# A change to a kernel

A Trainium2 kernel in Tile. Each change is traced through the code before it is run; then its result is given, and at the end why.

## The inputs

From the reference program:

~~~python
D_MODEL = 2048
BATCH = 1
SEQ = 256
DEPTH = 1
N_META = 16
POOL_WIDTH = D_MODEL
POOL_WINDOWS = (2, 4, 8, 16)
N_POOL_GROUPS = len(POOL_WINDOWS)
POOL_GROUP = POOL_WIDTH // N_POOL_GROUPS
CONV_WIDTH = D_MODEL
CONV_K = 3
N_BRANCHES = 2
FFN_HIDDEN = ((8 * D_MODEL // 3 + 255) // 256) * 256
IN_PROJ_WIDTH = POOL_WIDTH + 3 * CONV_WIDTH + N_BRANCHES * D_MODEL
EPS = 1e-6
kernel_name = "hybrid_pool_shortconv_gated_block"
_drawn_inputs = setup_inputs
def setup_inputs(seed: int = 0) -> dict:
    key = jax.random.key(seed)
    ks = jax.random.split(key, 16)
    f32 = jnp.float32
    nrm = lambda k, shape, scale: jax.random.normal(k, shape, f32) * scale
    return {
        "x": nrm(ks[0], (BATCH, SEQ, D_MODEL), 1.0),
        "meta_tokens": nrm(ks[1], (N_META, D_MODEL), 1.0),
        "norm_mix_g": 1.0 + nrm(ks[2], (D_MODEL,), 0.02),
        "w_in": nrm(ks[3], (D_MODEL, IN_PROJ_WIDTH), D_MODEL ** -0.5),
        "b_gate": nrm(ks[4], (N_BRANCHES * D_MODEL,), 0.02),
        "pool_w": nrm(ks[5], (N_POOL_GROUPS, POOL_GROUP, POOL_GROUP), POOL_GROUP ** -0.5),
        "pool_scale": 1.0 + nrm(ks[6], (POOL_WIDTH,), 0.02),
        "conv_w": nrm(ks[7], (CONV_K, CONV_WIDTH), CONV_K ** -0.5),
        "conv_out_w": nrm(ks[8], (CONV_WIDTH, D_MODEL), CONV_WIDTH ** -0.5),
        "w_o": nrm(ks[9], (D_MODEL, D_MODEL), D_MODEL ** -0.5),
        "norm_ffn_g": 1.0 + nrm(ks[10], (D_MODEL,), 0.02),
        "w_gate_up": nrm(ks[11], (D_MODEL, 2 * FFN_HIDDEN), D_MODEL ** -0.5),
        "w_down": nrm(ks[12], (FFN_HIDDEN, D_MODEL), FFN_HIDDEN ** -0.5),
        "norm_final_g": 1.0 + nrm(ks[13], (D_MODEL,), 0.02),
    }
def setup_inputs(seed=0):
    import zlib
    import numpy as np
    out = dict(_drawn_inputs(seed))
    spreads = {}
    factors = {'norm_mix_g': 2.862,
     'b_gate': 8.0,
     'pool_scale': 26.689,
     'norm_ffn_g': 14.405,
     'norm_final_g': 7.683}
    for name, (base, spread) in spreads.items():
        noise = np.random.default_rng([zlib.crc32(name.encode()), seed]).standard_normal(out[name].shape)
        drawn = base * np.exp(spread * noise) if base else spread * noise
        out[name] = __import__('jax').numpy.asarray(drawn.astype(out[name].dtype))
    for name, factor in factors.items():
        out[name] = (out[name] * factor).astype(out[name].dtype)
    return out
~~~

## The kernel

This version passes the check below. Lines that stand in the diff are not repeated here, as marked.

~~~python
from contextlib import ExitStack
import concourse.bass as bass
import concourse.tile as tile
from concourse import mybir
from concourse._compat import with_exitstack
from concourse.masks import make_identity
F32 = mybir.dt.float32
F32R = mybir.dt.float32r
AF = mybir.ActivationFunctionType
ALU = mybir.AluOpType
PSUM = bass.MemoryType.PSUM
P = 128
D = 2048
KT = D // P
NMETA = 16
SEQ = 256
T = NMETA + SEQ
HALO = 2
NH = SEQ + HALO
WINDOWS = (2, 4, 8, 16)
GT = KT // len(WINDOWS)
FF = 5632
FT = FF // P
EPS = 1e-6
CH = 8
HEAD = CH // 2
RAWS = 5
RING = 3
BW = 4
BC = BW * P
NC = D // BC
NB = SEQ // P
FC = FF // BC
# ... lines 34 to 40 stand in the diff
def block_kernel(ctx: ExitStack, tc: tile.TileContext, xT, xn, gfin, consts, spread, weights, out):
    nc = tc.nc
    one = ctx.enter_context(tc.tile_pool(name="one", bufs=1))
    apool = ctx.enter_context(tc.tile_pool(name="apool", bufs=1))
    wraw = ctx.enter_context(tc.tile_pool(name="wraw", bufs=RAWS))
    whi = ctx.enter_context(tc.tile_pool(name="whi", bufs=RING))
# ... lines 47 to 53 stand in the diff
    cst = one.tile([P, CPAD], F32, name="cst")
    xall = one.tile([P, KT, T], F32, name="xall", tag="stream")
    ones = one.tile([P, P], F32, name="ones")
    ident = one.tile([P, P], F32, name="ident")
    nc.scalar.dma_start(out=cst[:, :NCONST], in_=consts)
    nc.vector.memset(ones, 1.0)
    def col(base, j):
        return cst[:, base + j : base + j + 1]
    state = {"tile": 0, "loaded": 0, "cut": 0, "ready": 0, "bank": 0}
    def bank(tag=None):
        if tag is None:
            tag = "qc"[state["bank"] % 2]
            state["bank"] += 1
        return ps.tile([P, 512], F32, name="acc", tag=tag, bufs=4)
    def ring(name, n=SEQ):
        return tmp.tile([P, n], F32, name=name, tag="ring", bufs=10)
    def keep(name, slot):
        return tmp.tile([P, NH], F32, name=name, tag=f"keep{slot}")
    dummy = bank()
    for _ in range(WARM):
        nc.tensor.matmul(out=dummy[:, :P], lhsT=ones, rhs=ones, start=True, stop=True)
    make_identity(nc, ident)
    raws = {}
    n_chunks = weights.shape[0]
    def load(c, eng=None, parts=1):
        raw = wraw.tile([P, CH * P], F32, name="raw")
        step = CH * P // parts
        for s in range(0, CH * P, step):
# ... lines 82 to 94 stand in the diff
    def split_weights(j, parts=1):
        kind, c = jobs[j]
        if kind == 1:
            raw = raws.pop(c)
            hi, lo = part(j)
            step = CH * P // parts
            for s in range(0, CH * P, step):
                q = slice(s, s + step)
                cut(hi[:, q], lo[:, q], raw[:, q])
            splits[j] = hi, lo
        else:
            r0, r1_ = raws.pop(c), raws.pop(c + 1)
            b12, b11, b22, b21 = r0[:, :BC], r0[:, BC:], r1_[:, :BC], r1_[:, BC:]
            ta = sums.tile([P, 2 * BC], F32, name="ta")
            td = sums.tile([P, 2 * BC], F32, name="td")
            (ah, al), (bh, bl), (ch, cl), (dh, dl) = [part(j) for _ in range(4)]
            nc.vector.tensor_tensor(out=ta[:, :BC], in0=b11, in1=b12, op=ALU.add)
            cut(bh[:, :BC], bl[:, :BC], b11)
            nc.vector.tensor_tensor(out=ta[:, BC:], in0=b12, in1=b22, op=ALU.add)
            nc.vector.tensor_tensor(out=td[:, :BC], in0=ta[:, :BC], in1=b22, op=ALU.add)
            nc.vector.tensor_tensor(out=td[:, BC:], in0=td[:, :BC], in1=b21, op=ALU.add)
            cut(ah, al, ta)
            cut(dh, dl, td)
            cut(ch, cl, r1_)
            splits[j] = {"b11": (bh[:, :BC], bl[:, :BC]),
                         "t1": (ah[:, :BC], al[:, :BC]), "t3": (ah[:, BC:], al[:, BC:]),
                         "t2": (dh[:, :BC], dl[:, :BC]), "t4": (dh[:, BC:], dl[:, BC:]),
                         "b22": (ch[:, :BC], cl[:, :BC]), "b21": (ch[:, BC:], cl[:, BC:])}
        state["ready"] = j + 1
        state["cut"] = c + (1 if kind == 1 else 2)
    def advance(j):
        held_tiles[:] = [h for h in held_tiles if h[0] >= j]
        splits.pop(j - 1, None)
        while True:
            while state["loaded"] < min(state["cut"] + RAWS, n_chunks):
# ... lines 130 to 136 stand in the diff
        c, i = divmod(state["tile"], CH)
        if i == 0:
            advance(c)
        state["tile"] += 1
        hi, lo = splits[c]
        return hi[:, i * P : (i + 1) * P], lo[:, i * P : (i + 1) * P]
    def next_block():
        c, i = divmod(state["tile"], CH)
        assert i % BW == 0
        if i == 0:
            advance(c)
        state["tile"] += BW
        hi, lo = splits[c]
        return hi[:, i * P : (i + BW) * P], lo[:, i * P : (i + BW) * P]
    def mm_rows(p, a, b, block, first, last):
        hi, lo = block
        t = slice(a.shape[-1] - SEQ + b * P, a.shape[-1] - SEQ + (b + 1) * P)
        nc.tensor.matmul(out=p, lhsT=a[:, 0, t], rhs=hi, start=first, stop=False)
        nc.tensor.matmul(out=p, lhsT=a[:, 0, t], rhs=lo, start=False, stop=False)
        nc.tensor.matmul(out=p, lhsT=a[:, 1, t], rhs=hi, start=False, stop=last)
    def rows(acts):
        ps_ = [bank() for _ in range(NB)]
        for k, a in enumerate(acts):
            blk = next_block()
            for b in range(NB):
                mm_rows(ps_[b], a, b, blk, k == 0, k == len(acts) - 1)
        return ps_
    def mm_pair(p, a, off, first, last):
        hi, lo = next_tile()
        nc.tensor.matmul(out=p, lhsT=hi, rhs=a[:, :, off : off + SEQ], start=first, stop=False)
        nc.tensor.matmul(out=p[:, :SEQ], lhsT=lo, rhs=a[:, 0, off : off + SEQ], start=False, stop=last)
    def mm_flat(p, a, off, n, first, last):
        hi, lo = next_tile()
        p = p[:, :n]
        nc.tensor.matmul(out=p, lhsT=hi, rhs=a[:, 0, off : off + n], start=first, stop=False)
        nc.tensor.matmul(out=p, lhsT=hi, rhs=a[:, 1, off : off + n], start=False, stop=False)
        nc.tensor.matmul(out=p, lhsT=lo, rhs=a[:, 0, off : off + n], start=False, stop=last)
    def pair(rhs, off=0):
        p = bank()
        for i, a in enumerate(rhs):
            mm_pair(p, a, off, i == 0, i == len(rhs) - 1)
        return p
    def flat(rhs, off, n):
        p = bank()
        for i, a in enumerate(rhs):
            mm_flat(p, a, off, n, i == 0, i == len(rhs) - 1)
        return p
    def join(p):
        b = ring("b")
        nc.scalar.copy(out=b, in_=p[:, SEQ : 2 * SEQ])
        t = ring("t")
        nc.vector.tensor_tensor(out=t, in0=p[:, :SEQ], in1=b, op=ALU.add)
        return t
    def binary(o, a, b, op=ALU.mult):
        nc.vector.tensor_tensor(out=o, in0=a, in1=b, op=op)
        return o
    def split(dst, src, scale=None):
        n = src.shape[-1]
        hi, lo = dst[:, 0, :n], dst[:, 1, :n]
        if scale is None:
            nc.scalar.copy(out=hi, in_=src)
            nc.vector.tensor_tensor(out=lo, in0=src, in1=hi, op=ALU.subtract)
        else:
# ... lines 200 to 211 stand in the diff
    def turn(src, make, tag=None):
        for j in range(0, BW, 2):
            p = bank(tag)
            for i in range(2):
                for b in range(NB):
# ... lines 217 to 244 stand in the diff
            nc.scalar.activation(out=acc, in_=src, func=AF.Square)
            return
        sq = ring("sq", src.shape[-1])
        nc.scalar.activation(out=sq, in_=src, func=AF.Square)
        binary(acc, acc, sq, ALU.add)
    def rsqrt(r, ms, sd, y, y2, m2):
        nc.scalar.activation(out=sd, in_=ms, func=AF.Sqrt)
        nc.vector.reciprocal(out=y, in_=sd)
        nc.vector.tensor_tensor(out=y2, in0=y, in1=y, op=ALU.mult)
        nc.vector.scalar_tensor_tensor(out=m2, in0=ms, scalar=-0.5, in1=y2, op0=ALU.mult, op1=ALU.mult)
        nc.vector.scalar_tensor_tensor(out=r, in0=m2, scalar=1.5, in1=y, op0=ALU.add, op1=ALU.mult)
    def mean(o, p):
        nc.vector.tensor_scalar(out=o, in0=p, scalar1=1.0 / D, scalar2=EPS, op0=ALU.mult, op1=ALU.add)
    def rstd(acc, n, name):
        tot = bank()
# ... lines 260 to 270 stand in the diff
    for c in range(KT * HEAD // CH):
        k0 = c * CH // HEAD
        k1 = k0 + CH // HEAD
        parts = 2 if c == 0 else 1
        if c == 0:
            for k in range(k0, k1):
                nc.sync.dma_start(out=xall[:, k : k + 1, :], in_=xT[:, k : k + 1, :])
        else:
            nc.sync.dma_start(out=xall[:, k0:k1, :], in_=xT[:, k0:k1, :])
        load(c, nc.scalar if c == 0 else None, parts)
        state["loaded"] = c + 1
    for c in range(KT * HEAD // CH):
        k0 = c * CH // HEAD
        k1 = k0 + CH // HEAD
        xsp += [wide(xall[:, k, :], col(C_GMIX, k)) for k in range(k0, k1)]
        held_tiles.clear()
        split_weights(c, 2 if c == 0 else 1)
        for k in range(k0, k1):
            for m in range(HEAD):
                cc, i = divmod(state["tile"], CH)
                state["tile"] += 1
                hi, lo = splits[cc]
                hi, lo = hi[:, i * P : (i + 1) * P], lo[:, i * P : (i + 1) * P]
                p, a, f, last = heads[m][:, : SEQ + w0], xsp[k], NMETA - w0, k == KT - 1
                nc.tensor.matmul(out=p, lhsT=hi, rhs=a[:, 0, f:], start=k == 0, stop=False)
                nc.tensor.matmul(out=p, lhsT=hi, rhs=a[:, 1, f:], start=False, stop=False)
                nc.tensor.matmul(out=p, lhsT=lo, rhs=a[:, 0, f:], start=False, stop=last)
    acc1 = square_sum(T, "acc1")
    for k in range(KT):
        add_square(acc1, xall[:, k, :], k == 0)
    pooled = []
    def pool(j, p, r):
        w = WINDOWS[j // GT]
        n = SEQ + w
        u = binary(ring("u", n), p[:, :n], r[:, T - n :])
        s, lo, d = u, 0, 1
        while d < w:
            nxt = ring("win", n)
            nc.vector.tensor_tensor(out=nxt[:, lo + d :], in0=s[:, lo + d :], in1=s[:, lo : n - d], op=ALU.add)
            s, lo, d = nxt, lo + d, 2 * d
        pl = ring("pl")
        nc.vector.scalar_tensor_tensor(out=pl, in0=s[:, w:], scalar=1.0 / w, in1=u[:, w:],
                                       op0=ALU.mult, op1=ALU.subtract)
        pooled.append(narrow(pl, "a"))
    w = WINDOWS[HEAD // GT]
    p = flat(xsp, NMETA - w, SEQ + w)
    r1 = rstd(acc1, T, "r1")
    for j in range(HEAD):
        pool(j, heads[j], r1)
    pool(HEAD, p, r1)
# ... lines 321 to 332 stand in the diff
            o = ring("c1") if i == 1 else keep("cv", 1)[:, :SEQ]
# ... lines 334 to 402 stand in the diff
        j = state["job"]
        advance(j)
        state["job"] += 1
        return splits[j]
    def mm3(p, a, w, first, last):
        (ah, al), (wh, wl) = a, w
# ... lines 409 to 415 stand in the diff
        banks = {**plain, **prods}
        count = {k: 0 for k in banks}
        n_s = sum(s for _, s in plan)
        total = {k: n_s for k in prods}
        total.update({k: 2 * (len(plan) - n_s) + (n_s if k != "22" else -2 * held) for k in plain})
        def add(key, a, w):
            count[key] += 1
            mm3(banks[key], a, w, count[key] == 1, count[key] == total[key])
        def plain_step(f, k, w, keys):
            for key in keys:
                b, c = int(key[0]), int(key[1]) - 1
                add(key, f[f"a{b}{k + 1}"], [x[:, c * BC : (c + 1) * BC] for x in w])
        extra, kept = None, []
        for i, (m, s) in enumerate(plan):
            if m in late:
                late.pop(m)()
            if s:
                w = take()
                for key, a, b in UNIT:
                    add(key, forms[m][a], w[b])
            else:
                for k in range(2):
                    w = take()
                    if i < len(plan) - held:
                        plain_step(forms[m], k, w, ("11", "12", "21", "22"))
# ... lines 441 to 447 stand in the diff
                binary(e["12"], prods["p5"], e["12"], ALU.subtract)
# ... lines 449 to 457 stand in the diff
        for key in plain:
            b, cb = int(key[0]) - 1, 2 * g + int(key[1]) - 1
            h = hn[:, b, cb * BC : (cb + 1) * BC]
            binary(h, h, e[key], ALU.add)
        for key in plain:
            b, cb = int(key[0]) - 1, 2 * g + int(key[1]) - 1
            h = hn[:, b, cb * BC : (cb + 1) * BC]
            binary(h, plain[key], h, ALU.add)
            junk = tmr.tile([P, BC], F32, name="junk", tag="row", bufs=2)
            nc.scalar.activation(out=junk, in_=h, func=AF.Square, accum_out=sq2[:, b, cb : cb + 1])
        if g == 0:
            for b in range(NB):
                ms, s, sd = [st2[:, b, i : i + 1] for i in range(3)]
                binary(ms, sq2[:, b, 0:1], sq2[:, b, 1:2], ALU.add)
                mean(sd, ms)
                nc.scalar.activation(out=sd, in_=sd, func=AF.Sqrt)
                nc.vector.reciprocal(out=s, in_=sd)
    h_rows_of(2)
    h_rows_of(NC - 1)
    for b in range(NB):
        ms, s, sd, rest, r, y, y2, m2, sq = [st2[:, b, i : i + 1] for i in range(9)]
        binary(ms, ms, sq2[:, b, 2:3], ALU.add)
        binary(ms, ms, sq2[:, b, 3:4], ALU.add)
        mean(ms, ms)
        rsqrt(r, ms, sq, y, y2, m2)
        binary(rest, s, sd)
        nc.vector.tensor_scalar(out=rest, in0=rest, scalar1=-1.0, scalar2=2.0, op0=ALU.mult, op1=ALU.add)
        binary(rest, rest, sd)
        binary(rest, rest, r)
    a_rows = {}
    def turn_a(c, af, m0):
        def make(m, p):
            af[m0 + m] = pair_forms(p, lambda shape: slot(next(order), shape, F32R), m0 + m < 2)
        order = af["order"]
        turn(a_rows.pop(c), make, "q")
    def gate_up(c, late):
        plain, e, _, _ = group(hf, late)
        rest = [st2[:, b, 3:4] for b in range(NB)]
        out_ = []
        for b in range(NB):
            g, u = e[f"{b + 1}1"], e[f"{b + 1}2"]
            binary(g, plain[f"{b + 1}1"], g, ALU.add)
            sg = tmr.tile([P, BC], F32, name="sg", tag="row", bufs=2)
            nc.scalar.activation(out=sg, in_=g, func=AF.Sigmoid, scale=rest[b])
            binary(u, plain[f"{b + 1}2"], u, ALU.add)
            nc.vector.scalar_tensor_tensor(out=g, in0=g, scalar=rest[b], in1=sg, op0=ALU.mult, op1=ALU.mult)
            nc.vector.scalar_tensor_tensor(out=g, in0=u, scalar=rest[b], in1=g, op0=ALU.mult, op1=ALU.mult)
            out_.append(g)
        a_rows[c] = out_
    c = 0
    tail = {}
    for ci, n in enumerate(CHUNKS):
        af = {"order": iter(["a"] * slots["a"])}
        for i in range(n):
            late = {}
            if c == 0:
                late[KT // 2 - 4] = lambda: turn_h(NC - 2, "q")
                late[KT // 2 - 2] = lambda: turn_h(NC - 1, "q")
            elif i > 0:
                late[KT // 2 - 3] = lambda c=c, i=i: turn_a(c - 1, af, 2 * (i - 1))
            gate_up(c, late)
# ... lines 519 to 530 stand in the diff
        def square(b, i, q):
            nc.scalar.activation(out=junk[:, : q.stop - q.start], in_=hn[:, b, q], func=AF.Square,
                                 accum_out=sq[:, b, i : i + 1])
# ... lines 534 to 540 stand in the diff
                binary(base, sq[:, b, 0:1], part_, ALU.add)
                mean(base, base)
            elif i > 1:
                nc.vector.scalar_tensor_tensor(out=base if i < NC else ms, in0=part_, scalar=1.0 / D, in1=base,
                                               op0=ALU.mult, op1=ALU.add)
        def finish(b, between=lambda: None):
            ms, sd, y, y2, m2, r = [st[:, b, i : i + 1] for i in range(1, 7)]
# ... lines 548 to 554 stand in the diff
                    nc.vector.tensor_scalar(out=o, in0=o, scalar1=r, scalar2=None, op0=ALU.mult)
                (nc.sync if n_ < 2 else nc.scalar).dma_start(
                    out=out[b * P : (b + 1) * P, n_ * BC : (n_ + 1) * BC], in_=o)
        for g in range(NC // 2):
            late = {2 * n - 2: lambda: turn_a(c - 1, af, 2 * (n - 1))} if g == 0 else {}
            ends = last and g == NC // 2 - 1
            plain, e, kept, step = group(af, late, HELD if ends else 0)
            keys = [f"{b + 1}{i + 1}" for b in range(NB) for i in range(2)]
            for key in keys:
                b, cb = int(key[0]) - 1, 2 * g + int(key[1]) - 1
                h = hn[:, b, cb * BC : (cb + 1) * BC]
                binary(h, h, e[key], ALU.add)
            for key in keys:
                b, cb = int(key[0]) - 1, 2 * g + int(key[1]) - 1
                h = hn[:, b, cb * BC : (cb + 1) * BC]
                if ends and key == "22":
                    binary(h, plain[key], h, ALU.add)
                    lots = [slice(i * BC // 2, (i + 1) * BC // 2) for i in range(2)]
                    where = [slice(cb * BC + q.start, cb * BC + q.stop) for q in lots]
                    for i, q in enumerate(lots):
                        p = bank("q")[:, : BC // 2]
                        for n_, (f, k, w) in enumerate(kept):
                            mm3(p, f[f"a2{k + 1}"], [x[:, BC + q.start : BC + q.stop] for x in w], n_ == 0,
                                n_ == len(kept) - 1)
                        binary(h[:, q], p, h[:, q], ALU.add)
                        square(b, cb + i, where[i])
                    weigh(b, where[0])
                    gather(b, cb)
                    gather(b, cb + 1)
                    finish(b, lambda: weigh(b, where[1]))
                    continue
                for f, k, w in kept:
                    step(f, k, w, (key,))
                binary(h, plain[key], h, ALU.add)
                if last:
                    i, q = NC if cb == NC - 1 else cb, slice(cb * BC, (cb + 1) * BC)
                    square(b, i, q)
                    weigh(b, q)
                    gather(b, i)
                    if i == NC:
                        finish(b)
# ... lines 596 to 603 stand in the diff
def tiles_of(w):
# ... lines 605 to 616 stand in the diff
            at = (0, 3) if c + i == 0 else (1, 4) if (n - i) % 2 else (0, 3, 6)
            yield "up", c + i, 0, plan_of(KT // 2, at)
        for g in range(NC // 2):
            yield "down", c, g, plan_of(2 * n, (0,) if c + n == FC and g == 1 else (0, 3))
        c += n
def job_list(n_chunks):
    tail = [s for *_, plan in groups() for _, s in plan]
    c = n_chunks - 2 * len(tail)
    jobs = [(1, i) for i in range(c)]
    for s in tail:
        jobs += [(4, c)] if s else [(1, c), (1, c + 1)]
        c += 2
    return jobs
def by_rows(t):
    m, k = t.shape[:2]
    return t.reshape(m // BW, BW, k, P, P).transpose(0, 2, 1, 3, 4)
def stream_of(w_in, pool_w, conv_out_w, w_o, w_gate_up, w_down):
    import numpy as np
    wi = tiles_of(w_in)
# ... lines 636 to 651 stand in the diff
                rows += blocks[::-1] if s else blocks
    total = sum(r.size for r in rows) // (P * P)
    out = np.empty((total // CH, P, CH, P), wi.dtype)
    flat, i = out.transpose(0, 2, 1, 3), 0
    for r in rows:
        for t in r.reshape(-1, P, P):
            flat[i // CH, i % CH] = t
            i += 1
    return out.reshape(total // CH, P, CH * P)
def kernel(x, meta_tokens, norm_mix_g, w_in, b_gate, pool_w, pool_scale, conv_w, conv_out_w, w_o,
           norm_ffn_g, w_gate_up, w_down, norm_final_g):
    import numpy as np
    import concourse.bacc as bacc
    from concourse.bass_utils import run_bass_kernel_spmd
    def cols(v):
        return np.asarray(v).reshape(-1, P).T
    seq = np.concatenate([np.asarray(meta_tokens), np.asarray(x)[0]], axis=0)
    arrays = {
        "xT": np.ascontiguousarray(seq.reshape(T, KT, P).transpose(2, 1, 0)),
        "xn": np.ascontiguousarray(np.asarray(x)[0].reshape(NB, P, D).transpose(1, 0, 2)),
        "gfin": np.ascontiguousarray(np.broadcast_to(np.asarray(norm_final_g), (P, D))),
        "consts": np.ascontiguousarray(np.concatenate(
            [cols(v) for v in (norm_mix_g, conv_w, norm_ffn_g)], axis=1)),
        "spread": np.ascontiguousarray(np.broadcast_to(
# ... lines 676 to 682 stand in the diff
    with tile.TileContext(nc) as tc:
        block_kernel(tc, *args)
    r = run_bass_kernel_spmd(nc, [arrays], core_ids=[0])
    return r.results[0]["out"].reshape(1, SEQ, D)
~~~

## The check

Each version is built for the chip and then run in the instruction-level simulator with its race detector on. The run must end, and the outputs must be finite and agree with the reference within bounds. A version can fail by a data race, a semaphore race, a deadlock, NaN or inf, wrong values, a read of memory that it has not written, or a refusal by the build. The simulator fills memory that was never written with NaN and refuses most reads of bytes that still belong to an earlier tile. Tile gives a tile its slot at its first write; tiles of one tag take their slots in the order in which the code first writes them, while other ready work may be reordered; a deadlock over slots is found when the kernel is built. The race detector takes semaphore waits and drains, with what follows from them, as order. Queue order serves between TensorE's matmuls and transposes, except in the row-tile case below; on another engine it does not order a compute instruction's write after an earlier compute instruction's read, whatever the distance. It also counts as data races, when nothing orders them, two engines on one PSUM bank and 32-partition quadrant, reads included; two matmuls from different row tiles of one tiling mode into one bank and quadrant; and two Pool instructions in which different Q7 cores both read or both write the same 16 partitions, the cores being counted from each operand's start partition. A wait on an engine's compute instruction covers its earlier compute instructions. Most reads of SBUF or PSUM bytes last written under another tensor's name are refused, padding included.

## Change 1, to the kernel above

~~~diff
--- before.py
+++ after.py
@@ -34,7 +34,7 @@
 C_GMIX, C_CONV, C_GFFN = 0, 16, 64
 NCONST = 80
 CPAD = 96
-SPAD = 38
+SPAD = 60
 TPAD = 320
 T0 = TPAD - T
 @with_exitstack
@@ -47,7 +47,7 @@
     wlo = ctx.enter_context(tc.tile_pool(name="wlo", bufs=RING))
     ps = ctx.enter_context(tc.tile_pool(name="ps", bufs=4, space=PSUM))
     scope = ExitStack()
-    bpool = scope.enter_context(tc.tile_pool(name="bpool", bufs=KT))
+    bpool = scope.enter_context(tc.tile_pool(name="bpool", bufs=KT - 2 * MIXED))
     spool = scope.enter_context(tc.tile_pool(name="spool", bufs=KT))
     early = ExitStack()
     tmp = early.enter_context(tc.tile_pool(name="tmp", bufs=1))
@@ -82,13 +82,13 @@
             (eng or nc.sync).dma_start(out=raw[:, s : s + step], in_=weights[c, :, s : s + step])
         raws[c] = raw
     jobs, held_tiles, splits = job_list(n_chunks), [], {}
-    homes = [(whi, wlo)]
+    homes = [whi], [wlo]
     def part(j):
-        used = [sum(1 for _, h in held_tiles if h == i) for i in range(len(homes))]
+        used = [sum(1 for _, h in held_tiles if h == i) for i in range(len(homes[0]))]
         i = used.index(min(used))
         assert used[i] < RING
         held_tiles.append((j, i))
-        return (homes[i][0].tile([P, CH * P], F32R, name="hi"), homes[i][1].tile([P, CH * P], F32R, name="lo"))
+        return [home[i].tile([P, CH * P], F32R, name=n) for home, n in zip(homes, ("hi", "lo"))]
     def cut(hi, lo, raw):
         nc.scalar.copy(out=hi, in_=raw)
         nc.vector.tensor_tensor(out=lo, in0=raw, in1=hi, op=ALU.subtract)
@@ -130,7 +130,7 @@
                 load(state["loaded"])
                 state["loaded"] += 1
             r = state["ready"]
-            if r == len(jobs) or len(held_tiles) + jobs[r][0] > RING * len(homes):
+            if r == len(jobs) or len(held_tiles) + jobs[r][0] > RING * len(homes[0]):
                 return
             split_weights(r)
     def next_tile():
@@ -200,12 +200,14 @@
             nc.scalar.activation(out=hi, in_=src, func=AF.Copy, scale=scale)
             nc.vector.scalar_tensor_tensor(out=lo, in0=src, scalar=scale, in1=hi, op0=ALU.mult, op1=ALU.subtract)
         return dst[:, :, :n]
-    def wide(src, scale):
-        return split(spool.tile([P, 2, TPAD], F32R, name="xp")[:, :, T0:], src, scale)
+    def wide(src, scale=None):
+        return split(spool.tile([P, 2, TPAD], F32R, name="xp", tag="xp")[:, :, T0:], src, scale)
     slots = {"a": 20, "x": 8}
     def slot(tag, shape, dt=F32):
         if tag == "b":
-            return bpool.tile(shape, dt, name="zact")
+            return bpool.tile(shape, dt, name="zact", tag="b")
+        if tag == "s":
+            return spool.tile(shape, dt, name="hp", tag="xp")
         return apool.tile(shape, dt, name="act", tag=tag, bufs=slots[tag])
     def narrow(src, tag):
         return split(slot(tag, [P, 2, SEQ], F32R), src)
@@ -217,28 +219,29 @@
                     q = i * SEQ + b * P
                     nc.tensor.transpose(out=p[:, q : q + P], in_=src[b][:, (j + i) * P : (j + i + 1) * P], identity=ident)
             make(j // 2, p)
+    def forms_of(*t):
+        return {f"a{b + 1}{i + 1}": tuple(t[i][:, h, t[i].shape[-1] - SEQ + b * P :][:, :P] for h in range(2))
+                for i in range(2) for b in range(NB)}
     def pair_forms(p, tile_of, strassen, g=(None, None)):
         if not strassen:
             t = [split(tile_of([P, 2, SEQ]), p[:, i * SEQ : (i + 1) * SEQ], g[i]) for i in range(2)]
-            return {f"a{b + 1}{i + 1}": (t[i][:, 0, b * P : (b + 1) * P], t[i][:, 1, b * P : (b + 1) * P])
-                    for i in range(2) for b in range(NB)}
-        f = tmr.tile([P, 8, P], F32, name="f", tag="f", bufs=1)
-        pv = p.rearrange("p (i b t) -> p i b t", i=2, b=NB)
-        for i, dst in enumerate((f[:, 0:8:7, :], f[:, 1:3, :])):
-            if g[i] is None:
-                nc.scalar.copy(out=dst, in_=pv[:, i])
-            else:
-                nc.scalar.activation(out=dst, in_=pv[:, i], func=AF.Copy, scale=g[i])
-        binary(f[:, 3], f[:, 7], f[:, 2], ALU.subtract)
-        binary(f[:, 5], f[:, 0], f[:, 7], ALU.subtract)
-        binary(f[:, 4], f[:, 3], f[:, 0], ALU.subtract)
-        binary(f[:, 6], f[:, 1], f[:, 4], ALU.add)
+            return forms_of(*t)
+        f, d = [slot("x", [P, 4, P]) for _ in range(2)]
+        if g[0] is None:
+            nc.scalar.copy(out=f, in_=p)
+        else:
+            for i in range(2):
+                nc.scalar.activation(out=f[:, 2 * i : 2 * i + 2, :], in_=p[:, i * SEQ : (i + 1) * SEQ], func=AF.Copy,
+                                     scale=g[i])
+        binary(d[:, 0], f[:, 1], f[:, 3], ALU.subtract)
+        binary(d[:, 2], f[:, 0], f[:, 1], ALU.subtract)
+        binary(d[:, 1], d[:, 0], f[:, 0], ALU.subtract)
+        binary(d[:, 3], f[:, 2], d[:, 1], ALU.add)
         forms = {}
-        for h in range(2):
+        for names, src in zip(FORMS, (f, d)):
             hi, lo = tile_of([P, 4, P]), tile_of([P, 4, P])
-            cut(hi, lo, f[:, 4 * h : 4 * h + 4, :])
-            for i in range(4):
-                forms[FORMS[4 * h + i]] = (hi[:, i, :], lo[:, i, :])
+            cut(hi, lo, src)
+            forms.update({n: (hi[:, i, :], lo[:, i, :]) for i, n in enumerate(names)})
         return forms
     def add_square(acc, src, first):
         if first:
@@ -260,11 +263,11 @@
         nc.tensor.matmul(out=tot[:, :n], lhsT=ones, rhs=acc, start=True, stop=True)
         ms = ring("ms", n)
         mean(ms, tot[:, :n])
-        r = one.tile([P, n], F32, name=name)
+        r = tmp.tile([P, n], F32, name=name)
         rsqrt(r, ms, ring("sd", n), ring("y", n), ring("y2", n), ring("m2", n))
         return r
     def square_sum(n, name):
-        return one.tile([P, n], F32, name=name, tag="ssq")
+        return tmp.tile([P, n], F32, name=name, tag="ssq")
     xsp = []
     heads = [bank() for _ in range(HEAD)]
     w0 = WINDOWS[0]
@@ -321,12 +324,29 @@
     for j in range(HEAD + 1, KT):
         w = WINDOWS[j // GT]
         pool(j, flat(xsp, NMETA - w, SEQ + w), r1)
-    rh, rs = r1[:, T - NH :], r1[:, NMETA:]
-    zs = []
+    for k in range(KT):
+        x = xall[:, k, :]
+        nc.vector.scalar_tensor_tensor(out=x, in0=x, scalar=col(C_GMIX, k), in1=r1, op0=ALU.mult, op1=ALU.mult)
+    xsp = [wide(xall[:, k, :]) for k in range(KT)]
+    yp = {}
+    for c in range(NC):
+        sp = slot("b", [P, BC])
+        nc.gpsimd.dma_start(out=sp, in_=spread[:, 2, c * BC : (c + 1) * BC])
+        for b, p in enumerate(rows(pooled[c * GT : (c + 1) * GT])):
+            yp[b, c] = binary(slot("a", [P, BC]), p, sp)
+    xf, zf = [], []
+    for m in range(KT // 2):
+        if m < MIXED:
+            xm = slot("x", [P, BC])
+            for i in range(2):
+                nc.scalar.copy(out=xm[:, i * SEQ : (i + 1) * SEQ], in_=xall[:, 2 * m + i, NMETA:])
+            xf.append(pair_forms(xm, lambda shape: slot("ax"[m % 2], shape, F32R), True))
+        else:
+            xf.append(forms_of(*xsp[2 * m : 2 * m + 2]))
     for j in range(KT):
-        gc = binary(keep("gc", 0), flat(xsp, NMETA - HALO, NH)[:, :NH], rh)
-        v = binary(ring("v", NH), flat(xsp, NMETA - HALO, NH)[:, :NH], rh)
-        q = binary(ring("q", NH), gc, v)
+        gc = keep("gc", 0)
+        nc.scalar.copy(out=gc, in_=flat(xsp, NMETA - HALO, NH)[:, :NH])
+        q = binary(ring("q", NH), flat(xsp, NMETA - HALO, NH)[:, :NH], gc)
         y = ring("c0")
         nc.scalar.activation(out=y, in_=q[:, :SEQ], func=AF.Copy, scale=col(C_CONV, j))
         for i in (1, 2):
@@ -334,69 +354,24 @@
             nc.vector.scalar_tensor_tensor(out=o, in0=q[:, i : i + SEQ], scalar=col(C_CONV + i * KT, j), in1=y,
                                            op0=ALU.mult, op1=ALU.add)
             y = o
-        g = binary(ring("g"), join(pair(xsp, NMETA)), rs)
-        zs.append(narrow(binary(ring("z"), g, y), "b"))
-    r1p = one.tile([P, NB], F32, name="r1p")
-    p = bank()
-    for b in range(NB):
-        t = slice(NMETA + b * P, NMETA + (b + 1) * P)
-        nc.tensor.transpose(out=p[:, b * P : (b + 1) * P], in_=r1[:, t], identity=ident)
-    for b in range(NB):
-        nc.vector.tensor_copy(out=r1p[:, b : b + 1], in_=p[:, b * P : b * P + 1])
+        g = join(pair(xsp, NMETA))
+        if j % 2 == 0:
+            zm = slot("x", [P, BC])
+        binary(zm[:, j % 2 * SEQ : (j % 2 + 1) * SEQ], g, y)
+        if j % 2:
+            united = j // 2 < MIXED
+            zf.append(pair_forms(zm, lambda shape: slot("a" if united else "b", shape, F32R), united))
     early.close()
+    for homes_, n in zip(homes, ("whi2", "wlo2")):
+        homes_.append(scope.enter_context(tc.tile_pool(name=n, bufs=RING)))
+    sums = scope.enter_context(tc.tile_pool(name="sums", bufs=1))
     tmr = scope.enter_context(tc.tile_pool(name="tmr", bufs=1))
     sf, s_rows = {}, {}
     def turn_s(c, tag=None):
         def make(m, p):
             m += 2 * c
-            sf[m] = pair_forms(p, lambda shape: slot("a", shape, F32R), m < 2)
+            sf[m] = pair_forms(p, lambda shape: slot("a", shape, F32R), m // 2 == NC // 2)
         turn(s_rows.pop(c), make, tag)
-    def gates(bias):
-        gs = []
-        for b, p in enumerate(rows(xsp)):
-            g = slot("x", [P, BC])
-            nc.vector.scalar_tensor_tensor(out=g, in0=p, scalar=r1p[:, b : b + 1], in1=bias, op0=ALU.mult, op1=ALU.add)
-            nc.scalar.activation(out=g, in_=g, func=AF.Sigmoid)
-            gs.append(g)
-        return gs
-    for c in range(NC):
-        sp = tmr.tile([P, 3, BC], F32, name="sp", tag="sp", bufs=1)
-        nc.gpsimd.dma_start(out=sp, in_=spread[:, :, c * BC : (c + 1) * BC])
-        ga = gates(sp[:, 0, :])
-        for g in ga:
-            binary(g, g, sp[:, 2, :])
-        if c > 0:
-            turn_s(c - 1)
-        gb = gates(sp[:, 1, :])
-        for b, p in enumerate(rows(pooled[c * GT : (c + 1) * GT])):
-            binary(ga[b], p, ga[b])
-        for b, p in enumerate(rows(zs)):
-            binary(gb[b], p, gb[b])
-            binary(gb[b], gb[b], ga[b], ALU.add)
-        s_rows[c] = gb
-    scope.close()
-    homes.append(tuple(scope.enter_context(tc.tile_pool(name=n, bufs=RING)) for n in ("whi2", "wlo2")))
-    sums = scope.enter_context(tc.tile_pool(name="sums", bufs=1))
-    tmr = scope.enter_context(tc.tile_pool(name="tmr", bufs=1))
-    after = ExitStack()
-    hpool = after.enter_context(tc.tile_pool(name="hpool", bufs=KT + 2 * STRASSEN))
-    hn = one.tile([P, NB, D], F32, name="hn", tag="stream")
-    nc.gpsimd.dma_start(out=hn, in_=xn)
-    sq2 = one.tile([P, NB, NC], F32, name="sq2")
-    st2 = one.tile([P, NB, SPAD], F32, name="st2")
-    hf, h_rows = {}, {}
-    def h_rows_of(c):
-        h_rows[c] = []
-        for b in range(NB):
-            r = slot("x", [P, BC])
-            nc.scalar.activation(out=r, in_=hn[:, b, c * BC : (c + 1) * BC], func=AF.Copy, scale=st2[:, b, 1:2])
-            h_rows[c].append(r)
-    def turn_h(c, tag=None):
-        def make(m, p):
-            m += 2 * c
-            hf[m] = pair_forms(p, lambda shape: hpool.tile(shape, F32R, name="hp"), m < STRASSEN,
-                               [col(C_GFFN, 2 * m + i) for i in range(2)])
-        turn(h_rows.pop(c), make, tag)
     state["job"] = state["tile"] // CH
     plans = iter([plan for *_, plan in groups()])
     def take():
@@ -409,7 +384,7 @@
         nc.tensor.matmul(out=p, lhsT=ah, rhs=wh, start=first, stop=False)
         nc.tensor.matmul(out=p, lhsT=ah, rhs=wl, start=False, stop=False)
         nc.tensor.matmul(out=p, lhsT=al, rhs=wh, start=False, stop=last)
-    def group(forms, late, held=0):
+    def group(forms, late, held=0, home="x"):
         plan = next(plans)
         plain = {k: bank("c") for k in ("11", "12", "21", "22")}
         prods = {k: bank("q") for k in ("p1", "p5", "p6", "p7")}
@@ -441,7 +416,7 @@
                     else:
                         kept.append((forms[m], k, w))
             if s and all(not x for _, x in plan[i + 1 :]):
-                e = {k: slot("x", [P, BC]) for k in plain}
+                e = {k: slot(home, [P, BC]) for k in plain}
                 nc.scalar.copy(out=e["11"], in_=prods["p1"])
                 binary(e["12"], prods["p6"], e["11"], ALU.add)
                 binary(e["21"], prods["p7"], e["12"], ALU.add)
@@ -449,9 +424,53 @@
                 binary(e["22"], prods["p5"], e["21"], ALU.subtract)
                 extra = e
         return plain, extra, kept, plain_step
+    ys = one.tile([P, NB, D], F32, name="ys", tag="stream")
+    def places(plain, g):
+        for key in plain:
+            b, cb = int(key[0]) - 1, 2 * g + int(key[1]) - 1
+            yield key, b, cb, slice(cb * BC, (cb + 1) * BC)
+    for g in range(NC // 2):
+        plain, e, _, _ = group(zf, {})
+        for key, b, cb, q in places(plain, g):
+            binary(ys[:, b, q], plain[key], e[key], ALU.add)
+    for g in range(NC // 2):
+        late = {6: lambda: [turn_s(c, "q") for c in range(NC // 2)]} if g else {}
+        gates = []
+        for i in range(2):
+            bias = []
+            for cb in (2 * g, 2 * g + 1):
+                bias.append(slot("b", [P, BC]))
+                nc.gpsimd.dma_start(out=bias[-1], in_=spread[:, i, cb * BC : (cb + 1) * BC])
+            plain, e, _, _ = group(xf, late, home="b")
+            for key, b, cb, q in places(plain, g):
+                binary(e[key], plain[key], e[key], ALU.add)
+                binary(e[key], e[key], bias[cb - 2 * g], ALU.add)
+                nc.scalar.activation(out=e[key], in_=e[key], func=AF.Sigmoid)
+            for key, b, cb, q in places(plain, g):
+                binary(e[key], e[key], ys[:, b, q] if i else yp[b, cb])
+            gates.append(e)
+        for key, b, cb, q in places(plain, g):
+            s_rows.setdefault(cb, []).append(binary(gates[1][key], gates[1][key], gates[0][key], ALU.add))
+    hn = one.tile([P, NB, D], F32, name="hn", tag="stream")
+    nc.gpsimd.dma_start(out=hn, in_=xn)
+    sq2 = one.tile([P, NB, NC], F32, name="sq2")
+    st2 = one.tile([P, NB, SPAD], F32, name="st2")
+    hf, h_rows = {}, {}
+    def h_rows_of(c):
+        h_rows[c] = []
+        for b in range(NB):
+            r = slot("x", [P, BC])
+            nc.scalar.activation(out=r, in_=hn[:, b, c * BC : (c + 1) * BC], func=AF.Copy, scale=st2[:, b, 1:2])
+            h_rows[c].append(r)
+    def turn_h(c, tag=None):
+        def make(m, p):
+            m += 2 * c
+            hf[m] = pair_forms(p, lambda shape: slot("b" if m < 2 else "s", shape, F32R), m < STRASSEN,
+                               [col(C_GFFN, 2 * m + i) for i in range(2)])
+        turn(h_rows.pop(c), make, tag)
     for g in range(NC // 2):
         if g == 0:
-            late = {KT // 2 - 2: lambda: turn_s(NC - 1, "q")}
+            late = {NC: lambda: [turn_s(c, "q") for c in range(NC // 2, NC)]}
         else:
             late = {KT // 2 - 2: lambda: [(h_rows_of(i), turn_h(i, "q")) for i in range(2)]}
         plain, e, _, _ = group(sf, late)
@@ -519,12 +538,13 @@
             c += 1
         last = ci == len(CHUNKS) - 1
         if last:
-            after.close()
-            fin = scope.enter_context(tc.tile_pool(name="fin", bufs=1))
-            gf = fin.tile([P, D], F32, name="gf")
-            nc.gpsimd.dma_start(out=gf, in_=gfin)
-            hg = fin.tile([P, NB, D], F32, name="hg")
-            junk = fin.tile([P, BC], F32, name="junk")
+            gf, hg, junk = {}, {}, slot("b", [P, BC])
+            for c_ in range(NC):
+                gf[c_] = slot("s", [P, BC])
+                nc.gpsimd.dma_start(out=gf[c_], in_=gfin[:, c_ * BC : (c_ + 1) * BC])
+                for b in range(NB):
+                    hg[b, c_] = slot("b", [P, BC])
+            fin = tmr
             sq = fin.tile([P, NB, NC + 1], F32, name="sq")
             st = fin.tile([P, NB, 7], F32, name="st")
             preload = fin.tile([P, 1], F32, name="preload")
@@ -534,7 +554,9 @@
             if i == 0:
                 nc.scalar.activation(out=preload, in_=ones[:, 0:1], func=AF.Sqrt)
         def weigh(b, q):
-            nc.vector.tensor_tensor(out=hg[:, b, q], in0=hn[:, b, q], in1=gf[:, q], op=ALU.mult)
+            c_ = q.start // BC
+            r = slice(q.start - c_ * BC, q.stop - c_ * BC)
+            nc.vector.tensor_tensor(out=hg[b, c_][:, r], in0=hn[:, b, q], in1=gf[c_][:, r], op=ALU.mult)
         def gather(b, i):
             base, ms, part_ = st[:, b, 0:1], st[:, b, 1:2], sq[:, b, i : i + 1]
             if i == 1:
@@ -548,7 +570,7 @@
             between()
             rsqrt(r, ms, sd, y, y2, m2)
             for n_ in (0, 2, 1, 3):
-                o = hg[:, b, n_ * BC : (n_ + 1) * BC]
+                o = hg[b, n_]
                 if n_ == 2:
                     nc.scalar.activation(out=o, in_=o, func=AF.Copy, scale=r)
                 else:
@@ -596,8 +618,9 @@
     scope.close()
 HELD = 3
 STRASSEN = 3
+MIXED = 2
 CHUNKS = (4, 4, 3)
-FORMS = ("a11", "a12", "a22", "s1", "s2", "s3", "s4", "a21")
+FORMS = ("a11", "a21", "a12", "a22"), ("s1", "s2", "s3", "s4")
 UNIT = (("p1", "a11", "b11"), ("p5", "s1", "t1"), ("p6", "s2", "t2"), ("p7", "s3", "t3"),
         ("11", "a12", "b21"), ("12", "s4", "b22"), ("21", "a22", "t4"))
 WARM = 12
@@ -605,12 +628,18 @@
     import numpy as np
     k, m = w.shape
     return np.asarray(w).reshape(k // P, P, m // P, P).transpose(2, 0, 1, 3)
-def plan_of(n, at):
-    marked, plain = iter(range(len(at))), iter(range(len(at), n))
+def plan_of(n, at, first=0):
+    marked = range(first, first + len(at))
+    plain = iter([m for m in range(n) if m not in marked])
+    marked = iter(marked)
     return [(next(marked), True) if i in at else (next(plain), False) for i in range(n)]
 def groups():
+    for what in ("conv", "gates"):
+        for g in range(NC // 2):
+            for w in (what,) if what == "conv" else ("gate 0", "gate 1"):
+                yield w, 0, g, plan_of(KT // 2, (2, 5))
     for g in range(NC // 2):
-        yield "out", 0, g, plan_of(KT // 2, ((2, 5), (0, 3))[g])
+        yield "out", 0, g, plan_of(KT // 2, ((4, 7), (0, 3))[g], NC)
     c = 0
     for n in CHUNKS:
         for i in range(n):
@@ -636,16 +665,15 @@
     wp = np.concatenate([tiles_of(g) for g in np.asarray(pool_w)])
     wc, wo, wg, wd = (tiles_of(w) for w in (conv_out_w, w_o, w_gate_up, w_down))
     rows = [wi[:HEAD].transpose(1, 0, 2, 3)] + [wi[j] for j in range(HEAD, KT)]
+    rows += [by_rows(wp[c * BW : (c + 1) * BW]) for c in range(NC)]
     for j in range(KT):
         rows += [wi[2 * KT + j], wi[3 * KT + j], wi[KT + j]]
-    for c in range(NC):
-        j, k = c * BW, (c + 1) * BW
-        rows += [by_rows(w[j:k]) for w in (wi[4 * KT : 5 * KT], wi[5 * KT :], wp, wc)]
+    of = {"conv": wc, "gate 0": wi[4 * KT : 5 * KT], "gate 1": wi[5 * KT :], "out": wo, "up": wg, "down": wd}
     for what, c, g, plan in groups():
         if what == "up":
             w, k0, c1, c2 = wg, 0, c * BW, FT + c * BW
         else:
-            w, k0, c1, c2 = wo if what == "out" else wd, c * BW, 2 * g * BW, (2 * g + 1) * BW
+            w, k0, c1, c2 = of[what], c * BW, 2 * g * BW, (2 * g + 1) * BW
         for m, s in plan:
             for k in (k0 + 2 * m, k0 + 2 * m + 1):
                 blocks = [w[c1 : c1 + BW, k], w[c2 : c2 + BW, k]]
@@ -676,7 +704,8 @@
             np.concatenate([np.asarray(b_gate), np.asarray(pool_scale)]).reshape(1, 3, D), (P, 3, D))),
         "weights": stream_of(w_in, pool_w, conv_out_w, w_o, w_gate_up, w_down),
     }
-    nc = bacc.Bacc("TRN2", target_bir_lowering=False, num_devices=1)
+    nc = bacc.Bacc("TRN2", target_bir_lowering=False, num_devices=1,
+                   dynamic_dma_scratch_size=2048)
     args = [nc.dram_tensor(n, v.shape, mybir.dt.from_np(v.dtype), kind="ExternalInput").ap()
             for n, v in arrays.items()]
     args.append(nc.dram_tensor("out", (SEQ, D), F32, kind="ExternalOutput").ap())
~~~

### Trace

1. The diff, in order.
- `SPAD` 38 to 60: width of `st2`.
- `bpool` shrinks from 16 to `KT - 2 * MIXED` = 12 slots.
- `homes` becomes two lists; `part` and `advance` count `homes[0]`.
- `wide` gets the tag "xp" and an optional scale; `slot` gets "b" and "s" (`spool`).
- `pair_forms`: staging tile `f` (own tag "f" in `tmr`) becomes `f, d` from `slot("x", ...)`, tag "x", 8 slots; `FORMS` is regrouped.
- `r` and `ssq` move from `one` to `tmp`.
- x is normalised in place and split again; pooled products `yp` go to "a"; `xf`, `zf` are formed.
- The gates and conv output become Strassen `group` calls; `group` gets `home`; `ys` joins the tag "stream".
- `hpool` is replaced by "b" and "s".
- `turn_s` moves; the out plan starts at 4.
- The final `gf`, `hg`, `junk` take "s" and "b" slots.
- The weight stream is reordered; the DMA scratch becomes 2048.

2. Forms. The bank holds column `i*SEQ + b*P`, so `f` indices 0 to 3 are a11, a21, a12, a22, as `FORMS[0]` says. The removed code had s1 = f7 - f2 = a21 - a22, s3 = a11 - a21, s2 = s1 - a11, s4 = a12 + s2. The new `d[:, 0]`, `d[:, 2]`, `d[:, 1]`, `d[:, 3]` give the same. The values agree. `nc.scalar.copy(out=f, in_=p)` has [P,4,P] against [P,512], 512 elements on each side; no printed line shows a builder check on that, so nothing is concluded from it.

3. Weight stream. Tiles before the groups: 64 + 192, then 4 × 16 for the pool, then 48 × 16 = 768: 1088 tiles, 136 chunks of 8. `rows(pooled...)` starts at tile 256, so `assert i % BW == 0` holds. Groups run conv g0, g1, then gate 0 and gate 1 for each g, as the kernel loops do. `plan_of(8, (2, 5))` marks m = 0, 1, the united `xf` and `zf`. The out plan marks 4, 5, and `m // 2 == NC // 2` unites exactly those. Closed.

4. Does the normalised x keep its meaning? `x * g * r1` is written over `xall`, after the square sum and first `wide` calls have read it. The `rh`, `rs`, `r1p` factors are then rightly gone. `forms_of` starts at 272 - 256 + 128b = 16 + 128b, past the meta tokens. `ys`, then `hn`, reuse "stream" after their predecessors' last readers, which Tile orders. Closed.

5. Slots up to the gates.
- "a": 16 pooled + 2, falling to 8 `yp`; `xf[0]` adds 4; `zf[0]`, `zf[1]` add 8: 20 of 20.
- "x": m = 1 holds xm, f, d and four forms, 7; afterwards 4 stay. zm, f, d make 7. Conv `e` makes 4 + 4 = 8.
- "b": `zf` 2 to 7 take 12 of 12. Gates: `e` 4, bias 2, bias 2, `e` 4, or 12 at most; for g = 1 the four `s_rows` are turned at m = 6, after the first `e` and before the second.
These fit.

6. Slots from the output projection on. Out g = 0 has plan positions 0 to 3 plain, 4 marked; `late = {NC: ...}` fires at m = 4 before any product bank is written, so its "q" banks come first. "a" then holds 8 + 8 + 4 = 20. Out g = 1 writes `e` at position 3, then at m = 6 rows 2 and f, d 2: 4 + 2 + 2 = 8 of "x". `hf` takes 8 "b" and 4 + 10 = 14 of 16 "s". In the tail "b" holds 8 + 1 and "s" 4. These counts close too.

7. Space, in bytes per partition, later phase: `one` about 19328, `apool` 28 × 2048 = 57344, `wraw` 20480, `whi` and `wlo` 24576, `bpool` 24576, `spool` 16 × 2560 = 40960, the second pair 24576, `sums` 8192, `tmr` about 4096 plus small tiles: about 224200. The Trainium skill gives 224 KiB of SBUF per partition, 229376; less a 2048 scratch that leaves 227328. It fits by about 3 KiB on the printed tiles.

8. `f` now shares the tag "x" with `e`. Is `f` ever first written before an `e` that has to come first? In `gate_up` with i > 0, `late[KT // 2 - 3]` runs `turn_a` at m = 5. It calls `pair_forms(..., m0 + m < 2)`, so with i = 1, m0 = 0, both m are united and write `f` and `d`.
- n = 4, i = 1: (4 - 1) % 2 is 1, `at` is (1, 4). Order of m: 2, 0, 3, 4, 1, 5. `e` is written at position 4, before m = 5. "x" holds 2 rows + 4 + 2 = 8. Good.
- n = 4, i = 2: `at` is (0, 3, 6), but m0 = 2, so no `f`.
- n = 3 (the last of `CHUNKS`), i = 1: (3 - 1) % 2 is 0, so `at` is (0, 3, 6). Order of m: 0, 3, 4, 1, 5, 6, 2, 7. `turn_a` fires at position 4; `e` is first written at position 6, where `all(not x for _, x in plan[i + 1 :])` first holds.

9. Follow that last case, c = 9. `prods = {k: bank("q") ...}` are four banks, all first written at position 0 by `UNIT`. Tag "q" has `bufs=4`, so all are taken until `e` is formed: `nc.scalar.copy(out=e["11"], in_=prods["p1"])` and the lines after it are their readers. `turn(a_rows.pop(c), make, "q")` asks for another "q" bank, whose first write, a transpose, must wait for a product bank to be released.
Then the waits are:
- `nc.scalar.copy(out=f, in_=p)` waits for that transpose;
- `e["11"]` is a later first write of tag "x" than `f`, so it takes its slot after `f`;
- the product banks wait for `e`, and the transpose waits for the product banks.
This is a cycle, whatever number of "x" slots are free.

10. Does reordering break the cycle? Before the change it did: `f` had the tag "f", so the matmuls at positions 5 and 6 and the `e` lines could go ahead while the transposes waited. After the change those matmuls still may, but the `e` writes may not pass `f` within tag "x". Could the transposes use tag "c"? `bank(tag)` takes "q" as passed, and the four "c" banks hold `plain`. Could the product banks be released early? p1 is read only by the `e` line, and UNIT still adds to it at position 6. No way out is left.

11. Other `late` uses for the same pattern: gates g = 1 form `e` at position 5 and turn at m = 6; out g = 0 turns before the products open; in `gate_up(0)` m = 4 follows `e` at position 3 and is not united. The down group's `turn_a` has m0 = 2(n - 1) ≥ 4, so no `f`. Only the n = 3 chunk is caught.

12. Weighing. Values, stream order and slot counts close; space fits on the printed lines; the unmatched shapes in the scalar copy stay open. The cycle in `gate_up(9)` through tag "x" and bank tag "q" holds on every schedule and is found at the build, before any simulation. The forecast is a deadlock over slots.

Verdict before the run: it deadlocks (chance of passing: 9 in 100).

### Result

The version deadlocked.

~~~text
DeadlockException: Deadlock detected!
Tile acc_12522 (needed by I-12523, InstMatmult from kernel.py::220) is waiting for a slot of tag 'q' of pool 'ps' (bufs=4); all of that tag's slots are held by acc_12372, acc_12373, acc_12374, acc_12375.
Tile hi_12784 (needed by I-12786, InstTensorCopy from kernel.py::93) is waiting for a slot of tag 'hi' (without tag= or offset=, a tile's tag is its name) of pool 'whi' (bufs=3); all of that tag's slots are held by hi_12690, hi_12748, hi_12752.
Tile acc_12738 (needed by I-12772, InstMatmult from kernel.py::384) is waiting for a slot of tag 'c' of pool 'ps' (bufs=4); all of that tag's slots are held by acc_12368, acc_12369, acc_12370, acc_12371.
Tile hi_12802 (needed by I-12804, InstTensorCopy from kernel.py::93) is waiting for a slot of tag 'hi' (without tag= or offset=, a tile's tag is its name) of pool 'whi2' (bufs=3); all of that tag's slots are held by hi_12696, hi_12750, hi_12754.
Tile raw_12788 (needed by I-12789, InstDMACopy from kernel.py::82) is waiting for a slot of tag 'raw' (without tag= or offset=, a tile's tag is its name) of pool 'wraw' (bufs=5); all of that tag's slots are held by raw_12658, raw_12694, raw_12700, raw_12768, raw_12770.
If the tiles on a line above must be live at the same time, raise bufs= for their tag or give some of them another tag.
  line 712, in kernel: with tile.TileContext(nc) as tc:
~~~

## Trying a fix

Step 9 found it: acc_12522, the transpose of line 220, waits for tag 'q', whose four slots acc_12372 to acc_12375 are the product banks; their readers, the `e` lines, stand behind `f` in tag "x". The turn must therefore follow `e` in every plan, hence m = 7.

~~~diff
--- before.py
+++ after.py
@@ -534,5 +534,5 @@
                 late[KT // 2 - 2] = lambda: turn_h(NC - 1, "q")
             elif i > 0:
-                late[KT // 2 - 3] = lambda c=c, i=i: turn_a(c - 1, af, 2 * (i - 1))
+                late[KT // 2 - 1] = lambda c=c, i=i: turn_a(c - 1, af, 2 * (i - 1))
             gate_up(c, late)
             c += 1
~~~

m = 7 is never marked and stands last in all three plans, after `e` at position 4 or 6, so the product banks have their readers before the transposes ask for "q". Tag "x" still peaks at two rows, four `e`, `f` and `d`: 8 of 8. Stream and sums are unchanged. What remains is risk the deadlock hid: values and races in the new gate groups. Chance of passing: 83 in 100.

The patched version passed the check.

The pass confirms that the patch cures the slot cycle, for the check; the patched version was not run on a chip. "must therefore follow `e` in every plan" is too wide: only the turn at i = 1 writes `f`, and of those only the one with n = 3 deadlocked. The later turns move too, giving up their earlier place among the matmuls. "`e` at position 4 or 6" leaves out plan (0, 3), with `e` at 3 and no `turn_a`.

## Why change 1 failed

The deciding rule, from the check's text, is that tiles of one tag are first written in code order; it holds however many slots the tag has. In the earlier passing kernel `f` had its own tag "f" in `tmr`, so `e` could drain the product banks while the turn's transposes waited for one.

On a chip. The build stops while the instructions are being ordered, so no program exists and nothing reaches a chip.

The trace in hindsight. Steps 8 and 9 decided the case: the order 0, 3, 4, 1, 5, 6, 2, 7 recounts from `plan_of(KT // 2, (0, 3, 6))`, and c = 9 follows from chunks 4, 4, 3. The message agrees with step 10: four "q" banks are held, and a further bank of tag "c" is already being asked for at the matmul line. It names no tile of tag "x": that `e` stands behind `f` follows from the code and the rule on first writes, and the pass after the turn alone was moved bears it out.

The patched version keeps `nc.scalar.copy(out=f, in_=p)` and the same pools, which settles step 2's open shape doubt and step 7's narrow space for this check; 224128 bytes plus small tiles recounts. It also leaves the turns in the gate, output and down groups where they were, so its pass bears out step 11 for those. For the n = 4 chunks at i = 1 the patched run does not test step 8's order, since their turn moved too; the failed build had already got past them if, as the trace holds, it stopped at c = 9.

To carry over. When scratch tiles move into a tag shared with tiles that drain PSUM banks, list the first writes of that tag in code order for every schedule variant, the short last chunk included. Check that no earlier tile in the tag depends on a bank that only a later one can free.
